# A change to a kernel

A Trainium2 kernel in raw Bass. Each change is traced through the code before it is run; then its result is given, and at the end why.

## The inputs

From the reference program:

~~~python
D_MODEL = 1024
BATCH = 1
SEQ = 1024
DEPTH = 1
DEC_BATCH = 1
DEC_SEQ = 32
PAST_LEN = 512
CHUNK = 64
D_PLE = 256
D_MIX = D_MODEL
D_A = D_MIX // 4
H_A = 4
GMLP_CHUNK = 128
D_B = D_MIX // 4
CONV_W = 3
D_C = D_MIX // 2
H_C = 4
DV_C = D_C // H_C
DK_C = DV_C // 2
GATE_RANK = 16
GATE_TAU = 16.0
D_FF = 2816
EPS = 1e-6
SPLIT_SIZES = (D_A, D_A, D_B, D_B, D_B, H_C * DK_C, H_C * DK_C, D_C, D_C, GATE_RANK)
P_TOT = sum(SPLIT_SIZES)
SPLIT_IDX = tuple(int(s) for s in np.cumsum(SPLIT_SIZES)[:-1])
kernel_name = "hybrid_streaming_gmlp_conv_gla_step"
_drawn_inputs = setup_inputs
def setup_inputs(seed: int = 0) -> dict:
    key = jax.random.key(seed)
    ks = jax.random.split(key, 32)
    def nrm(k, shape, scale=1.0):
        return jax.random.normal(k, shape, jnp.float32) * scale
    def gain(k, shape):
        return 1.0 + 0.05 * jax.random.normal(k, shape, jnp.float32)
    return {
        "x_prompt": nrm(ks[0], (BATCH, SEQ, D_MODEL)),
        "x_sample": nrm(ks[1], (DEC_BATCH, DEC_SEQ, D_MODEL)),
        "p_prompt": nrm(ks[2], (DEPTH, BATCH, SEQ, D_PLE)),
        "p_sample": nrm(ks[3], (DEPTH, DEC_BATCH, DEC_SEQ, D_PLE)),
        "state_conv": nrm(ks[4], (DEPTH, DEC_BATCH, CONV_W - 1, D_B)),
        "state_gla": nrm(ks[5], (DEPTH, DEC_BATCH, H_C, DK_C, DV_C), 0.5),
        "norm_ffn1": gain(ks[6], (DEPTH, D_MODEL)),
        "w_ffn1_gate": nrm(ks[7], (DEPTH, D_MODEL, D_FF), D_MODEL ** -0.5),
        "w_ffn1_up": nrm(ks[8], (DEPTH, D_MODEL, D_FF), D_MODEL ** -0.5),
        "w_ffn1_down": nrm(ks[9], (DEPTH, D_FF, D_MODEL), D_FF ** -0.5),
        "norm_mix": gain(ks[10], (DEPTH, D_MODEL)),
        "w_in": nrm(ks[11], (DEPTH, D_MODEL, P_TOT), D_MODEL ** -0.5),
        "w_s": nrm(ks[12], (DEPTH, H_A, GMLP_CHUNK, GMLP_CHUNK), GMLP_CHUNK ** -0.5),
        "b_s": 1.0 + 0.01 * jax.random.normal(ks[13], (DEPTH, H_A, GMLP_CHUNK), jnp.float32),
        "conv_w": nrm(ks[14], (DEPTH, CONV_W, D_B), CONV_W ** -0.5),
        "w_gate2": nrm(ks[15], (DEPTH, GATE_RANK, H_C * DK_C), GATE_RANK ** -0.5),
        "b_gate2": nrm(ks[16], (DEPTH, H_C * DK_C), 0.1),
        "gla_norm": gain(ks[17], (DEPTH, D_C)),
        "w_o": nrm(ks[18], (DEPTH, D_MIX, D_MODEL), D_MIX ** -0.5),
        "norm_ffn2": gain(ks[19], (DEPTH, D_MODEL)),
        "w_ffn2_gate": nrm(ks[20], (DEPTH, D_MODEL, D_FF), D_MODEL ** -0.5),
        "w_ffn2_up": nrm(ks[21], (DEPTH, D_MODEL, D_FF), D_MODEL ** -0.5),
        "w_ffn2_down": nrm(ks[22], (DEPTH, D_FF, D_MODEL), D_FF ** -0.5),
        "norm_ple": gain(ks[23], (DEPTH, D_MODEL)),
        "w_ple_gate": nrm(ks[24], (DEPTH, D_MODEL, D_MODEL), D_MODEL ** -0.5),
        "w_ple_proj": nrm(ks[25], (DEPTH, D_PLE, D_MODEL), D_PLE ** -0.5),
        "final_norm": gain(ks[26], (D_MODEL,)),
    }
def setup_inputs(seed=0):
    import zlib
    import numpy as np
    out = dict(_drawn_inputs(seed))
    spreads = {}
    factors = {'b_s': 8.0, 'gla_norm': 3.966, 'norm_ffn2': 3.879, 'norm_ple': 8.0}
    for name, (base, spread) in spreads.items():
        noise = np.random.default_rng([zlib.crc32(name.encode()), seed]).standard_normal(out[name].shape)
        drawn = base * np.exp(spread * noise) if base else spread * noise
        out[name] = __import__('jax').numpy.asarray(drawn.astype(out[name].dtype))
    for name, factor in factors.items():
        out[name] = (out[name] * factor).astype(out[name].dtype)
    return out
~~~

## The kernel

This version passes the check below. Parts that the changes do not touch are left out, as marked.

~~~python
from contextlib import ExitStack
import concourse.bass as bass
from concourse import mybir
P = 128
F32 = mybir.dt.float32
F32R = mybir.dt.float32r
ALU = mybir.AluOpType
ACT = mybir.ActivationFunctionType
def hybrid_trunk(nc, a, o):
    (y_prompt, y_sample, conv_prompt, gla_prompt, conv_sample, gla_sample, v_sample) = o
    depth, batch, seq, d_ple = a["p_prompt"].shape
    _, dec_batch, dec, d = a["x_sample"].shape[0:1] + a["x_sample"].shape[0:1] + a["x_sample"].shape[1:]
# ... lines 13 to 15 left out
    KT = d // P
# ... lines 17 to 20 left out
    NTILE = seq // P
# ... lines 22 to 50 left out
            for _ in range(PAIRS):
                for _ in range(2):
                    take_unit(take(SET_A))
                    take_unit(take(SET_B, counted=False))
                for _ in range(2):
                    tiles = [take((SET_A, SET_B)[j % 2]) for j in range(4)]
                    take_unit(tiles[3])
        def down(self, j, pair=PAIRS - 1):
            return j % 2, (self.a, self.b)[j % 2] + STEP * pair + 2 + j // 2
    ffn1 = Ffn()
    g_gl = take(SET_A)
    u_gl = take_unit(g_gl)
    g_va = [take(SET_B), take(SET_A)]
    u_va = [take_unit(g) for g in g_va]
    g_z = [take(SET_B), take(SET_A)]
    g_qkv = [take((SET_B, SET_A)[i % 2]) for i in range(8)]
    u_qkv = [take_unit(g) for g in g_qkv]
    g_big = [take(SET_A) for _ in range(NTILE + 1)]
    u_big = [take_unit(g) for g in g_big]
    g_r = g_big[NTILE:] + [take((SET_B, SET_A)[i % 2]) for i in range(3)]
    u_r = u_big[NTILE:] + [take_unit(g) for g in g_r[1:]]
    g_wo = [take((SET_A, SET_B)[j % 2]) for j in range(KT)]
    u_wo = [take_unit(g) for g in g_wo]
    ffn2 = Ffn()
    g_gate = [take(SET_A) for _ in range(KT)]
    g_proj = [take(SET_B, counted=False) for _ in range(KT)]
# ... lines 77 to 83 stand in the diff
    NROUND = 3
    N_STATE_OUT = 9
    N_MIX_IN = GL_ROWS // rank + heads + 2
    def at_step(value, i, add=STEP):
        return value + add * i
    def used_up(n, i=0):
        if isinstance(i, int):
            n, i = n + STEP * i, 0
            return done[n - 2]
        s, count = done[n - 2 + STEP]
        return s, count - STEP + STEP * i
    ctx = ExitStack()
    with ctx:
        base = (nc.sbuf_base + 63) // 64 * 64
        top = [base]
        def at(name, shape, dt=F32, offset=None):
            n = 4
            for s in shape[1:]:
                n *= s
            if offset is None:
                offset = top[0]
                top[0] += (n + 31) // 32 * 32
            return nc.alloc_sbuf_tensor_at(name, shape, dt, offset=offset)
        x = at("x", [P, KT, T])
        late = x
        xh = at("xh", [P, KT, T], F32R)
        xl = at("xl", [P, KT, T], F32R)
        wst = [at(f"wst{b}", [P, KT, P]) for b in range(2)]
        wh = [at(f"wh{b}", [P, KT, P], F32R) for b in range(2)]
        wl = [at(f"wl{b}", [P, KT, P], F32R) for b in range(2)]
# ... lines 114 to 118 left out
        cols = at("cols", [P, 48])
# ... lines 120 to 156 left out
        decay = at("decay", [P, NPAIR, 2 * NTILE + 1])
        w2 = at("w2", [P, 2 * P])
        ln = at("ln", [P, 16])
        keep_hi = at("keep_hi", [P, P])
        keep_lo = at("keep_lo", [P, P])
        top[0] = max(top[0], ffn_end)
        assert top[0] <= nc.sbuf_usable_end, (top[0], nc.sbuf_usable_end)
        gl = mix[0:GL_ROWS, V_, :]
        gl_parts = at("gl_parts", [P, T], F32R, offset=st_a.manual_sbuf_range[0])[0:GL_ROWS]
        w2_parts = at("w2_parts", [P, 2 * P], F32R, offset=v_n.manual_sbuf_range[0])[0:GL_ROWS]
        ws_in = st_q
        reset = acc
        flat = mix[:].rearrange("p a b -> p (a b)")
        ZW = T + 4
        zp = flat[:, 0:2 * ZW].rearrange("p (c t) -> p c t", c=2)
        cacc = flat[:, 2 * ZW:3 * ZW - 2]
        diag_o = st_a[:].rearrange("p a b -> p (a b)")[:, 0:T]
        r_gate = at("r_gate", [P, T], offset=ke_n.manual_sbuf_range[0])
        osq = acc
        assert ke_n.manual_sbuf_range[0] + T * 4 <= a_t.manual_sbuf_range[1] and 3 * ZW <= 4 * T
        ps = ctx.enter_context(nc.psum_tensor("ps", [P, 8, 512], F32))
        SETS = (0, 3)
        x_dram = nc.dram_tensor("x_spill", [P, KT, T], F32).ap()
        def sem(name):
            return ctx.enter_context(nc.semaphore(name))
# ... lines 182 to 187 stand in the diff
        ones_set = sem("ones_set")
        mask_set = sem("mask_set")
        small_in = sem("small_in")
        gain_in = sem("gain_in")
        x_in = [sem(f"x_in{i}") for i in range(NTILE + 1)]
        rows_t = sem("rows_t")
        cols_set = sem("cols_set")
        xt_full = sem("xt_full")
        xt_dve = sem("xt_dve")
        xt_act = sem("xt_act")
        x_sq = sem("x_sq")
        xh_used = sem("xh_used")
        xg_hi = sem("xg_hi")
        xg_lo = sem("xg_lo")
        sq_set = sem("sq_set")
        sq_added = sem("sq_added")
        rs_cols = sem("rs_cols")
        rms_set = sem("rms_set")
        inv_set = sem("inv_set")
        diag_set = sem("diag_set")
        r_full = sem("r_full")
        r_set = sem("r_set")
        g_silu = sem("g_silu")
        g_silu_r = sem("g_silu_r")
        h_set = sem("h_set")
# ... lines 213 to 313 left out
        X_BANKS = [(3, 5, 1)[t % 3] if t < TILE_ENDS[1] else (3, 5)[t % 2] for t in range(NTILE)] + [7]
# ... lines 315 to 319 left out
        def rows_of(t):
            return slice(t * P, min(t * P + P, T))
        def rank_parts(b, m):
            return wh[b][:, :, 0:GL_ROWS].rearrange("p k (c m r) -> p k c m r", c=3, m=2)[:, :, :, m, :]
        def rank_columns(b):
            return wst[b][:, :, 0:rank].unsqueeze(2).broadcast_to([P, KT, 3, rank])
        def wait_copied(eng, n):
            by_act = sum(t < n for t in BY_ACT)
# ... lines 328 to 335 left out
        def fin_row(t):
            return slice(0, P) if t < NTILE else slice(P - dec, P)
# ... lines 338 to 341 left out
        row_of, n_rows = {}, 0
        for name, n in ROWS:
            row_of[name] = n_rows
            n_rows += n
        assert n_rows <= 48
        GAIN = [row_of[n] for n in ("norm_ffn1", "norm_mix", "norm_ffn2", "norm_ple")]
        def gain(norm, j):
            return cols[:, GAIN[norm] + j:GAIN[norm] + j + 1]
# ... lines 350 to 357 left out
        def _(sp):
            def load(n, src, i=0, dst=None):
                b = n % 2
                if not (isinstance(i, int) and n + STEP * i < 2):
                    sp.wait_ge(w_lo, at_step(n - 1, i))
                sp.dma_start(wst[b][:] if dst is None else dst, src).then_inc(w_landed[b], 16)
            def column_tile(w, cs):
                return w[0, :, cs].rearrange("(k p) n -> p k n", p=P)
            def load_pair(f, wg, wu, wd, i, loaded=0):
# ... lines 367 to 370 left out
                for half in range(2):
                    n = f.unit + 4 + half
                    src = wd[0, bass.ds(i * 2 * P, 2 * P), half * 4 * P:(half + 1) * 4 * P]
                    load(n, src.rearrange("(k p) n -> p k n", p=P), i,
                         wst[n % 2][:].rearrange("p (k q) n -> p k (q n)", k=2))
            ffn_w1 = (a["w_ffn1_gate"], a["w_ffn1_up"], a["w_ffn1_down"])
            ffn_w2 = (a["w_ffn2_gate"], a["w_ffn2_up"], a["w_ffn2_down"])
            def load_row(name, n, signal):
                v = a[name][0] if name != "state_conv" else a[name][0, 0]
                v = v.rearrange("w (c p) -> (w c) p", p=P) if len(v.shape) == 2 else \
                    v.rearrange("(c p) -> c p", p=P)
                sp.dma_start(rows[row_of[name]:row_of[name] + n, :], v).then_inc(signal, 16)
            def load_x(t):
                if t < NTILE:
                    sp.dma_start(xin[:, t, :], a["x_prompt"][0, t * P:t * P + P, :]).then_inc(x_in[t], 16)
                else:
                    sp.dma_start(xin_s[0:dec, :], a["x_sample"][0]).then_inc(x_in[t], 16)
            load_x(0)
            load_row(*ROWS[0], gain_in)
            for t in range(1, TILE_ENDS[0]):
                load_x(t)
            load(ffn1.unit, column_tile(ffn_w1[0], slice(0, P)))
            for t in range(TILE_ENDS[0], TILE_ENDS[1]):
                load_x(t)
            for name, n in ROWS[1:]:
                load_row(name, n, small_in)
# ... lines 397 to 402 stand in the diff
            load(u_gl, column_tile(a["w_in"], slice(COL_GL, COL_GL + rank)),
                 dst=wst[u_gl % 2][:, :, 0:rank])
            tiles = [COL_VA, COL_VA + 1, COL_Q, COL_Q + 1, COL_K, COL_K + 1, COL_V, COL_V + 1,
                     COL_V + 2, COL_V + 3] + [COL_B + i for i in range(6)] + [COL_U, COL_U + 1] + \
                    [COL_R + i for i in range(heads)]
            for i, c in enumerate(tiles):
                load(u_va[0] + i, column_tile(a["w_in"], slice(c * P, c * P + P)))
                if i == 0:
                    for j in range(KT):
                        s, use = ffn1.down(j)
                        sp.wait_ge(free[s], released[s][use])
                        sp.dma_start(x_dram[:, j, :], x[:, j, :]).then_inc(spilled, 16)
                if i == 1:
                    sp.wait_ge(rs_cols, 1)
                    for m in range(GL_ROWS // rank):
                        sp.dma_start(w2[m * rank:m * rank + rank, :], a["w_gate2"][0]).then_inc(mix_in, 16)
                    for h in range(heads):
                        sp.dma_start(bias[64 * (h % 2):64 * (h % 2) + 64, h // 2, :],
                                     a["b_s"][0, h:h + 1, :].broadcast_to([64, P])).then_inc(mix_in, 16)
                    for e in range(2):
                        sp.dma_start(s_in[64 * e:64 * e + 64, :, :],
                                     a["state_gla"][0, 0].rearrange("(q e) k v -> e k q v", e=2)[e]
                                     ).then_inc(mix_in, 16)
                    sp.dma_start(ws_in[:], a["w_s"][0].rearrange("h i j -> i h j")).then_inc(ws_landed, 16)
            sp.wait_ge(s0_set, NTILE)
            sp.wait_ge(s1_set, NTILE + 1)
            sp.wait_ge(va_n_set, NTILE + 1)
            for dst, s in ((gla_prompt, s0), (gla_sample, s1)):
                for e in range(2):
                    sp.dma_start(dst[0, 0].rearrange("(q e) k v -> e k q v", e=2)[e],
                                 s[64 * e:64 * e + 64, :, :]).then_inc(state_out, 16)
            sp.dma_start(v_sample[0, 0], va_n[0:dec, :]).then_inc(state_out, 16)
            sp.wait_ge(z_set, 2)
            with nc.allow_non_contiguous_dma("two columns of z a stream, 1024 numbers in all"):
                for c in range(2):
                    for dst, end in ((conv_prompt, seq + 2), (conv_sample, ZW)):
                        sp.dma_start(dst[0, 0][:, c * P:c * P + P].rearrange("w p -> p w"),
                                     zp[:, c, end - 2:end]).then_inc(state_out, 16)
            for j in range(KT):
                load(u_wo[j], column_tile(a["w_o"], slice(j * P, j * P + P)))
                if j == 0:
                    sp.wait_ge(ya_set, 2)
                    sp.wait_ge(yb_set, 2)
                    sp.wait_ge(spilled, 16 * KT)
                    sp.dma_start(x[:], x_dram).then_inc(reloaded, 16)
            load_pair(ffn2, *ffn_w2, 0)
            sp.wait_ge(y_lo, KT)
            sp.wait_ge(state_out, 16 * N_STATE_OUT)
            sp.dma_start(pnat[:, 0:NTILE, :], a["p_prompt"][0, 0].rearrange("(t p) c -> p t c", p=P)
                         ).then_inc(p_in, 16)
            sp.dma_start(pnat[0:dec, NTILE, :], a["p_sample"][0, 0]).then_inc(p_in, 16)
            sp.dma_start(wpst[:], a["w_ple_proj"][0].rearrange("(k p) n -> p k n", p=P)).then_inc(p_in, 16)
            with sp.Fori(1, PAIRS) as i:
                load_pair(ffn2, *ffn_w2, i)
            for j in range(KT):
                load(u_ple[j], column_tile(a["w_ple_gate"], slice(j * P, j * P + P)))
                if j == 0:
                    sp.wait_ge(p_copied, NROUND)
                    sp.dma_start(g_final, a["final_norm"].rearrange("(o n) -> o n", o=1)
                                 .broadcast_to([P, d])).then_inc(gf_in, 16)
            for t in range(NTILE + 1):
                sp.wait_ge(fin_set, t + 1)
                if t < NTILE:
                    sp.dma_start(y_prompt[0, t * P:t * P + P, :], y_out(t)).then_inc(outs[t % 4], 16)
                else:
                    sp.dma_start(y_sample[0], y_out(t)[P - dec:P]).then_inc(outs[t % 4], 16)
            for b in range(4):
                sp.wait_ge(outs[b], 16 * len(range(b, NTILE + 1, 4)))
            sp.wait_ge(state_out, 16 * N_STATE_OUT)
        @block.gpsimd
        def _(pool):
            def add_squares(norm):
                for j in range(1, KT):
                    pool.wait_ge(sq_set, KT * (norm - 1) + j + 1)
                    if j > 1:
                        pool.wait_ge(sq_added, (KT - 1) * (norm - 1) + j - 1)
                    pool.tensor_tensor(acc[:], acc[:], sq[:, j % 2, :], ALU.add).then_inc(sq_added, 1)
            def silu_times_r(n_silu, n_h):
                pool.wait_ge(g_silu, n_silu)
                if n_h is not None:
                    pool.wait_ge(h_set, n_h)
                pool.tensor_tensor(sr[:], sg[:], r[:], ALU.mult).then_inc(g_silu_r, 1)
            def ffn_pairs(before):
                def pair(i):
                    n = before + i
                    first = isinstance(n, int) and n == 0
                    silu_times_r(n * 2 + 1, None if first else n * (1 + NB))
                    silu_times_r(n * 2 + 2, n * (1 + NB) + 1)
                pair(0)
                with pool.Fori(1, PAIRS) as i:
                    pair(i)
            pool.memset(ones[:], 1.0).then_inc(ones_set, 1)
            pool.memset(eps[:], EPS).then_inc(ones_set, 1)
            pool.memset(ident[:], 0.0).then_inc(ones_set, 1)
            pool.wait_ge(ones_set, 3)
# ... lines 498 to 504 stand in the diff
            pool.memset(reset[:], 1.0).then_inc(reset_set, 1)
            pool.wait_ge(reset_set, 1)
            pool.memset(reset[:].rearrange("p (b n) -> p b n", n=dec)[:, 0:T // dec:L // dec, 0:1], 0.0
                        ).then_inc(reset_set, 1)
            for m, big in ((keep_hi, 3e38), (keep_lo, -3e38)):
                pool.memset(m[:], big).then_inc(mask_set, 1)
            pool.wait_ge(mask_set, 2)
            for m in (keep_hi, keep_lo):
                pool.memset(m[0:L, L:P], 0.0).then_inc(mask_set, 1)
            pool.wait_ge(mask_set, 4)
            for m in (keep_hi, keep_lo):
                pool.affine_select(out=m[:], in_=m[:], compare_op=ALU.is_ge, fill=0.0, base=0,
                                   pattern=[[1, P]], channel_multiplier=-1).then_inc(mask_set, 1)
            pool.wait_ge(ws_landed, 16)
            pool.memset(ws_in[0:L, :, L:P], 0.0).then_inc(ws_masked, 1)
            pool.memset(ke_n[:], 0.0).then_inc(zeroed, 1)
            pool.memset(s0[:], 0.0).then_inc(zeroed, 1)
            for c in range(NPAIR):
                pool.wait_ge(e_pos, c + 1)
                pool.tensor_copy(decay[:, c, 0:2 * NTILE], mix[:, Q_ + c, L - 1:seq:L])
                pool.tensor_copy(decay[:, c, 2 * NTILE:2 * NTILE + 1], mix[:, Q_ + c, T - 1:T]
                                 ).then_inc(decay_set, 1)
                pool.wait_ge(decay_set, c + 1)
                pool.tensor_tensor(mix[:, Q_ + c, :], mix[:, Q_ + c, :], r[:], ALU.mult).then_inc(e_r, 1)
                pool.wait_ge(e_neg, c + 1)
# ... lines 530 to 547 left out
            for c in range(2):
                pool.memset(zp[:, c, 0:2], 0.0)
                first = row_of["state_conv"] + c
                pool.tensor_copy(zp[:, c, seq + 2:seq + 4], cols[:, first:first + 3:2])
# ... lines 552 to 581 left out
                pool.tensor_tensor(x[:, j, :], x[:, j, :], h32[:], ALU.add).then_inc(x_added, 1)
        @block.scalar
        def _(act):
            def split_hi(n, i=0, width=P):
                b = n % 2
                act.wait_ge(w_landed[b], 16 * (n // 2 + 1 + STEP // 2 * i))
                wait_used(act, n, i)
                if width == rank:
                    act.activation(rank_parts(b, 0), rank_columns(b), ACT.Copy).then_inc(w_hi, 1)
                else:
                    act.activation(wh[b][:], wst[b][:], ACT.Copy).then_inc(w_hi, 1)
            def x_square(t):
                w = P if t < NTILE else dec
                src = xin[:, t, :] if t < NTILE else xin_s[0:dec, :]
                act.wait_ge(x_in[t], 16)
                if t > 0:
                    act.wait_ge(x_sq, t)
                act.activation(sg[0:w, 0:d], src, ACT.Square, accum_out=ss[0:w, t:t + 1]).then_inc(x_sq, 1)
            def x_hi(norm, j):
                act.activation(xh[:, j, :], x[:, j, :], ACT.Copy, scale=gain(norm, j)).then_inc(xg_hi, 1)
            def square(norm, j):
                if j == 0 and norm > 1:
                    act.wait_ge(rs_cols, norm - 1)
                if j > 2:
                    act.wait_ge(sq_added, (KT - 1) * (norm - 1) + j - 2)
                act.activation(acc[:] if j == 0 else sq[:, j % 2, :], x[:, j, :], ACT.Square
# ... lines 608 to 614 stand in the diff
                else:
                    act.wait_ge(rs_cols, norm)
                    sums_ = ps[:, 6, :]
                act.activation(rcol[:, 0:NTILE], sums_[:, 0:NTILE], ACT.Sqrt, bias=eps[:], scale=1.0 / d)
                act.activation(rcol[0:dec, NTILE:NTILE + 1], sums_[0:dec, NTILE:NTILE + 1], ACT.Sqrt,
                               bias=eps[0:dec], scale=1.0 / d).then_inc(rms_set, 1)
            def norm_copies(norm):
                act.wait_ge(r_full, 2 * norm + 1)
                act.activation(r[:, 0:seq].rearrange("p (b n) -> p b n", b=2), ps[:, 6:8, :], ACT.Copy
                               ).then_inc(r_set, 1)
                act.wait_ge(r_full, 2 * norm + 2)
                act.activation(r[:, seq:T], ps[:, 6, 0:dec], ACT.Copy).then_inc(r_set, 1)
            def silu(f, q, i, k):
                act.wait_ge(free[SET_A], at_step(released[SET_A][f.a + q], i))
                if not (isinstance(k, int) and k == 0):
                    act.wait_ge(g_silu_r, k)
                act.activation(sg[:], tg[:], ACT.Silu).then_inc(g_silu, 1)
            def h_part(n, q, cols_):
                act.wait_ge(h_set, n)
                act.activation(hh[:, q, cols_], h32[:, cols_], ACT.Copy).then_inc(h_hi, 1)
            def ffn(f, before, norm, extra=None):
                def pair(i, first=False, last=False):
                    n = f.unit
                    k = before + i
                    split_hi(n + 1, i)
# ... lines 640 to 645 left out
                    silu(f, 0, i, 2 * k)
                    if not first:
                        split_hi(n + 2, i)
                    h_part((1 + NB) * k + 1, 0, slice(0, T))
                    split_hi(n + 3, i)
                    silu(f, 1, i, 2 * k + 1)
                    split_hi(n + 4, i)
                    for blk in range(NB):
                        h_part((1 + NB) * k + 2 + blk, 1, slice(blk * TB, blk * TB + TB))
                    split_hi(n + 5, i)
                    for j in range(KT if last else 0):
                        if j == KT // 2:
                            split_hi(n + 6, i, rank if norm == 0 else P)
                        s, use = f.down(j)
                        act.wait_ge(free[s], released[s][use])
                        square(norm + 1, j)
                        x_hi(norm + 1, j)
                    if not last:
                        split_hi(n + 6, i)
                return pair
            def p_copies():
                for g in range(NROUND):
                    act.wait_ge(p_full, g + 1)
                    w = min(4 * P, T - 4 * P * g)
                    act.activation(p_t[:, :, 4 * P * g:4 * P * g + w], ps[:, 6:8, 0:w], ACT.Copy
# ... lines 671 to 677 stand in the diff
                        act.wait_ge(xt_full, t + 1)
                        act.activation(x[:, :, rows_of(t)], x_ps(t)[:, :, 0:rows_of(t).stop - t * P],
                                       ACT.Copy).then_inc(xt_act, 1)
                copied = TILE_ENDS[blk]
                if blk == 0:
                    split_hi(ffn1.unit)
                    act.wait_ge(cols_set, 1)
                wait_copied(act, copied)
# ... lines 686 to 693 stand in the diff
                pair(i)
            pair(PAIRS - 1, last=True)
            split_hi(u_va[0])
            norm_roots(1)
            split_hi(u_va[1])
            norm_copies(1)
            act.wait_ge(mix_in, 16 * N_MIX_IN)
            act.activation(w2_parts, w2[0:GL_ROWS, :], ACT.Copy).then_inc(w2_set, 1)
            act.wait_ge(free[g_gl[0]], released[g_gl[0]][g_gl[1]])
            act.activation(gl_parts, gl, ACT.Copy).then_inc(gl_set, 1)
            split_hi(u_qkv[0])
            for c in range(NPAIR):
                s, use = g_z[c]
                act.wait_ge(full[s], use + 1)
                act.activation(mix[:, KE + c, :].rearrange("p (b n) -> p b n", b=NB), banks(s), ACT.Abs,
                               bias=cols[:, row_of["b_gate2"] + c:row_of["b_gate2"] + c + 1]
                               ).then_inc(z_abs, 1)
                act.wait_ge(z_abs, c + 1)
                act.activation(mix[:, KE + c, :], mix[:, KE + c, :], ACT.Exp, scale=-1.0).then_inc(z_exp, 1)
                act.wait_ge(z_exp, c + 1)
                act.activation(mix[:, KE + c, :], mix[:, KE + c, :], ACT.Ln, bias=ones[:, 0:1]
                               ).then_inc(z_log, 1)
                if c == 0:
                    split_hi(u_qkv[1])
            split_hi(u_qkv[2])
# ... lines 719 to 727 left out
            def mixers(p, e, w=P):
# ... lines 729 to 743 left out
                act.activation(wh[n % 2][:], wst[n % 2][:], ACT.Copy).then_inc(w_hi, 1)
# ... lines 745 to 767 left out
            def conv_first(c):
# ... lines 769 to 772 left out
                act.activation(cacc, zp[:, c, 0:ZW - 2], ACT.Copy, scale=cols[:, tap:tap + 1]
# ... lines 774 to 847 left out
            def last_sigmoid(blk):
                cs = slice(blk * TB, blk * TB + TB)
# ... lines 850 to 878 left out
        def _(dve):
            def split_lo(n, i=0, width=P):
                b = n % 2
                dve.wait_ge(w_hi, at_step(n + 1, i))
                if width == rank:
                    dve.tensor_tensor(rank_parts(b, 1), rank_columns(b), rank_parts(b, 0).bitcast(F32),
                                      ALU.subtract).then_inc(w_lo, 1)
                else:
                    dve.tensor_tensor(wl[b][:], wst[b][:], wh[b][:].bitcast(F32), ALU.subtract
                                      ).then_inc(w_lo, 1)
            def x_lo(norm, j):
                dve.wait_ge(xg_hi, xg_before(norm) + j + 1)
                dve.scalar_tensor_tensor(xl[:, j, :], x[:, j, :], gain(norm, j), xh[:, j, :].bitcast(F32),
                                         ALU.mult, ALU.subtract).then_inc(xg_lo, 1)
# ... lines 893 to 906 left out
            def ffn(f, before, norm):
                def pair(i, first=False, last=False):
# ... lines 909 to 917 left out
                    def h_lo_part(m, q, cs):
                        dve.wait_ge(h_hi, nh + m)
                        dve.tensor_tensor(hl[:, q, cs], h32[:, cs], hh[:, q, cs].bitcast(F32),
                                          ALU.subtract).then_inc(h_lo, 1)
# ... lines 922 to 934 left out
                    h_lo_part(1, 0, slice(0, T))
                    scale_gate(1)
                    split_lo(n + 4, i)
                    for blk in range(NB):
                        cs = slice(blk * TB, blk * TB + TB)
# ... lines 940 to 946 left out
                                          ).then_inc(h_set, 1)
                        h_lo_part(2 + blk, 1, cs)
                    split_lo(n + 5, i)
                    for j in range(KT):
                        if j == (KT - 2 if last else KT // 2):
                            split_lo(n + 6, i, rank if last and norm == 0 else P)
                        s = j % 2
                        dve.wait_ge(full[s], at_step((f.a, f.b)[s] + 3 + j // 2, i))
                        if i is not None and not first:
                            dve.wait_ge(free[s], at_step(released[s][f.down(j, 0)[1]] - RELEASES[s], i,
                                                         RELEASES[s]))
                        dve.scalar_tensor_tensor(blocks(x[:, j, :]), banks(s), 0.5, blocks(x[:, j, :]),
                                                 ALU.mult, ALU.add).then_inc(free[s], 1)
                        if last and j > 0:
                            x_lo(norm + 1, j - 1)
                    if last:
                        x_lo(norm + 1, KT - 1)
                return pair
            copied = 0
            for blk in range(NB):
                for t in range(copied, TILE_ENDS[blk]):
                    if t not in BY_ACT:
                        dve.wait_ge(xt_full, t + 1)
                        dve.tensor_copy(x[:, :, rows_of(t)], x_ps(t)[:, :, 0:rows_of(t).stop - t * P]
                                        ).then_inc(xt_dve, 1)
# ... lines 972 to 981 stand in the diff
                    dve.wait_ge(xg_hi, KT * blk + j + 1)
                    if blk == 0 and j == 0:
# ... lines 984 to 990 stand in the diff
                pair(i)
            pair(PAIRS - 1, last=True)
            def result(use):
                s, u = use
                dve.wait_ge(full[s], u + 1)
                return banks(s)
            def keep(use, slot):
                src = result(use)
                dve.tensor_tensor(blocks(mix[:, slot, :]), src, blocks(r[:]), ALU.mult
                                  ).then_inc(free[use[0]], 1)
            split_lo(u_va[0])
            finish_norm(1)
            split_lo(u_va[1])
            dve.wait_ge(r_set, 4)
            s, use = g_gl
            dve.wait_ge(full[s], use + 1)
            dve.tensor_tensor(blocks(gl), banks(s)[0:GL_ROWS], blocks(r[0:GL_ROWS]), ALU.mult
                              ).then_inc(free[s], 1)
            dve.wait_ge(w2_set, 1)
            rows_ = slice(2 * GLW, 3 * GLW)
            dve.tensor_tensor(w2_parts[rows_], w2[rows_, :], w2_parts[rows_].bitcast(F32), ALU.subtract
                              ).then_inc(w2_low, 1)
            dve.wait_ge(gl_set, 1)
            rows_ = slice(GLW, 2 * GLW)
            dve.tensor_tensor(gl_parts[rows_], gl[rows_], gl_parts[rows_].bitcast(F32), ALU.subtract
                              ).then_inc(gl_low, 1)
            split_lo(u_qkv[0])
            def z_min(c):
                s, use = g_z[c]
                dve.wait_ge(z_abs, c + 1)
                dve.tensor_scalar(blocks(mix[:, K_ + c, :]), banks(s),
                                  cols[:, row_of["b_gate2"] + c:row_of["b_gate2"] + c + 1], 0.0,
# ... lines 1023 to 1031 left out
            for c in range(NPAIR):
# ... lines 1033 to 1035 left out
                dve.tensor_tensor(mix[:, K_ + c, :], mix[:, K_ + c, :], mix[:, KE + c, :], ALU.subtract
# ... lines 1037 to 1068 left out
            def mixers(p, e, w=P):
# ... lines 1070 to 1074 left out
                dve.wait_ge(w_hi, n + 1 + 2 * p)
                dve.tensor_tensor(wl[n % 2][:], wst[n % 2][:], wh[n % 2][:].bitcast(F32), ALU.subtract
                                  ).then_inc(w_lo, 1)
# ... lines 1078 to 1087 left out
                for m in range(nblk):
                    rs = slice(L * m, min(L * m + L, w))
# ... lines 1090 to 1097 left out
                dve.tensor_scalar(va_n[0:w, :], va, ln[0:w, 6:7], ln[0:w, 9:10], ALU.subtract, ALU.mult
# ... lines 1099 to 1159 left out
            def o_norm(h):
                g = cols[:, row_of["gla_norm"] + h:row_of["gla_norm"] + h + 1]
# ... lines 1162 to 1168 left out
            def conv(c):
                dve.wait_ge(conv_begun, c + 1)
                for m in range(1, 3):
# ... lines 1172 to 1174 left out
                    dve.scalar_tensor_tensor(cacc, zp[:, c, m:m + ZW - 2], cols[:, tap:tap + 1], cacc,
                                             ALU.mult, ALU.add).then_inc(conv_acc, 1)
            def y_part(k):
                dve.wait_ge(y_hi, k + 1)
                dve.tensor_tensor(xl[:, k, :], y_of(k), xh[:, k, :].bitcast(F32), ALU.subtract
# ... lines 1180 to 1223 left out
            dve.tensor_tensor(wpl[:], wpst[:], wph[:].bitcast(F32), ALU.subtract).then_inc(wp_lo, 1)
# ... lines 1225 to 1227 left out
            for c in range(2):
                dve.wait_ge(p_hi, c + 1)
                dve.tensor_tensor(hl[:, c, :], p_t[:, c, :], hh[:, c, :].bitcast(F32), ALU.subtract
# ... lines 1231 to 1249 left out
            def last_gate_scaled(blk):
                cs = slice(blk * TB, blk * TB + TB)
# ... lines 1252 to 1256 left out
            def last_tile_added(blk):
                cs = slice(blk * TB, blk * TB + TB)
# ... lines 1259 to 1292 left out
        def _(pe):
# ... lines 1294 to 1309 left out
            def project(n, s, i=0, ready=None, hooks={}, by_block=None, tell_used=False):
                pe.wait_ge(w_lo, at_step(n + 1, i))
                b = n % 2
                def tile(k, blks):
                    return three_passes(lambda blk: ps[:, SETS[s] + blk, 0:TB], wh[b][:, k, :],
                                        wl[b][:, k, :], xh[:, k, :], xl[:, k, :], blks, k == 0, k == KT - 1)
# ... lines 1316 to 1335 left out
                    last = pe.matmul(ps[0:w, 6, c0 + t:c0 + t + 1], column_sums[:, t * P:t * P + w], ones[:, 0:1],
                                     start=True, stop=True)
                last.then_inc(signal, 1)
            def spread(dg, signal):
                for m in range(2):
                    last = pe.matmul(ps[:, 6 + m, :], ones[:], dg[:, m * 512:m * 512 + 512],
                                     start=True, stop=True)
                last.then_inc(signal, 1)
            def spread_sample(dg, signal):
                pe.matmul(ps[:, 6, 0:dec], ones[0:dec, :], dg[0:dec, seq:T], start=True, stop=True
                          ).then_inc(signal, 1)
            def norm_sums(norm):
                sums(acc, sq_added, (KT - 1) * norm, rs_cols)
            def norm_spread(norm):
                pe.wait_ge(diag_set, norm + 1)
                spread(diag, r_full)
            def norm_spread_sample(norm):
                pe.wait_ge(r_set, 2 * norm + 1)
                spread_sample(diag, r_full)
            def ffn(f, before, norm, last_hooks={}):
                def pair(i, first=False, last=False):
                    k = before + i
                    nh = (1 + NB) * k
                    n = f.unit
                    if not (first and norm == 0):
                        wait_free(SET_A, f.a, i)
# ... lines 1362 to 1368 stand in the diff
                    wait_free(SET_A, f.a + 1, i)
                    project(n + 2, SET_A, i)
                    pe.wait_ge(h_set, nh + 1)
                    project(n + 3, SET_B, i, by_block=True)
                    for j in range(KT):
                        s = j % 2
                        if j % 4 == 0:
                            pe.wait_ge(w_lo, at_step(n + 5 + j // 4, i))
                        if j == 1:
                            pe.wait_ge(h_set, nh + 1 + NB)
                        else:
                            wait_free(s, (f.a, f.b)[s] + 2 + j // 2, i)
                        b = (n + 4 + j // 4) % 2
                        def down(q, blks):
                            m = q * 4 + j % 4
                            return three_passes(lambda blk: ps[:, SETS[s] + blk, 0:TB], wh[b][:, m, :],
                                                wl[b][:, m, :], hh[:, q, :], hl[:, q, :], blks,
                                                q == 0, q == 1)
                        if j == 0:
                            pe.wait_ge(h_lo, nh + 1)
                        last_mm = down(0, range(NB))
                        if j == 0:
                            for blk in range(NB):
                                pe.wait_ge(h_lo, nh + 2 + blk)
                                last_mm = down(1, (blk,))
                        else:
                            last_mm = down(1, range(NB))
                        last_mm.then_inc(full[s], 1)
                return pair
            def x_tile(t):
                pe.wait_ge(x_in[t], 16)
                if t == NTILE:
                    pe.wait_ge(cols_set, 2)
                earlier = [u for u in range(t) if X_BANKS[u] == X_BANKS[t]]
                if earlier:
                    wait_copied(pe, earlier[-1] + 1)
                w = P if t < NTILE else dec
                src = xin[:, t, :] if t < NTILE else xin_s[0:dec, :]
                for j in range(KT):
                    last = pe.transpose(x_ps(t)[:, j, 0:w], src[:, j * P:j * P + P], ident[0:w, 0:w])
                last.then_inc(xt_full, 1)
            def rows_as_columns(n):
                pe.transpose(ps[:, 7, 0:n], rows[0:n, :], ident[0:n, 0:n]).then_inc(rows_t, 1)
            pe.wait_ge(ones_set, 1)
            for _ in range(7):
                pe.matmul(ps[:, 7, 0:P], ones[:], ones[:], start=True, stop=True)
            pe.wait_ge(ones_set, 4)
            x_tile(0)
            pe.wait_ge(gain_in, 16)
            rows_as_columns(KT)
# ... lines 1419 to 1431 stand in the diff
                    last = three_passes(lambda blk: ps[:, blk, 0:TB], wh[0][:, k, :], wl[0][:, k, :],
                                        xh[:, k, :], xl[:, k, :], (blk,), k == 0, k == KT - 1)
            last.then_inc(full[SET_A], 1)
            wait_copied(pe, NTILE + 1)
            pair = ffn(ffn1, 0, 0)
            pair(0, first=True)
            with pe.Fori(1, PAIRS - 1) as i:
                pair(i)
            pair(PAIRS - 1, last=True)
            def project_rank(n, s):
                pe.wait_ge(w_lo, n + 1)
                for k in range(KT):
                    pe.wait_ge(xg_lo, xg_before(1) + k + 1)
                    for x_ in (xh, xl):
                        for blk in range(NB):
                            last = pe.matmul(ps[0:GL_ROWS, SETS[s] + blk, 0:TB], wh[n % 2][:, k, 0:GL_ROWS],
                                             x_[:, k, blk * TB:blk * TB + TB],
                                             start=k == 0 and x_ is xh, stop=k == KT - 1 and x_ is xl)
                    if k == KT - 1:
                        last.then_inc(full[s], 1)
                    if k == 6:
                        norm_sums(1)
            wait_free(*g_gl)
            project_rank(u_gl, SET_A)
            wait_free(*g_va[0])
# ... lines 1457 to 1477 left out
            def mixers(p, e, w=P):
# ... lines 1479 to 1519 left out
                pe.wait_ge(w_lo, n + 1 + 2 * p)
                pe.wait_ge(free[SET_A], released[SET_A][g_big[0][1]] - 1 + t)
                def beside(ks):
                    for k in ks:
                        last = three_passes(lambda blk: ps[:, blk, 0:TB], wh[b][:, k, :], wl[b][:, k, :],
# ... lines 1525 to 1527 left out
                beside((0, 1, 2))
# ... lines 1529 to 1546 left out
                beside((3, 4, 5))
# ... lines 1548 to 1562 left out
                beside((6, 7))
# ... lines 1564 to 1636 left out
            pe.wait_ge(w_lo, n + 1)
            for blk in range(NB):
                for k in range(KT):
# ... lines 1640 to 1642 left out
                    last = three_passes(lambda blk: ps[:, 2 * blk, 0:TB], wh[n % 2][:, k, :], wl[n % 2][:, k, :],
# ... lines 1644 to 1684 left out
~~~

## The check

Each version is built for the chip and then run in the instruction-level simulator with its race detector on. The run must end, and the outputs must be finite and agree with the reference within bounds. A version can fail by a data race, a semaphore race, a deadlock, NaN or inf, wrong values, a read of memory that it has not written, or a refusal by the build. The simulator fills memory that was never written with NaN and refuses most reads of bytes that still belong to an earlier tile. The race detector takes semaphore waits and drains, with what follows from them, as order. Queue order serves between TensorE's matmuls and transposes, except in the row-tile case below; on another engine it does not order a compute instruction's write after an earlier compute instruction's read, whatever the distance. It also counts as data races, when nothing orders them, two engines on one PSUM bank and 32-partition quadrant, reads included; two matmuls from different row tiles of one tiling mode into one bank and quadrant; and two Pool instructions in which different Q7 cores both read or both write the same 16 partitions, the cores being counted from each operand's start partition. A wait on an engine's compute instruction covers its earlier compute instructions. Most reads of SBUF or PSUM bytes last written under another tensor's name are refused, padding included.

## Change 1, to the kernel above

~~~diff
--- before.py
+++ after.py
@@ -77,7 +77,7 @@
     FIN_TILES = [range(0, TB // P), range(TB // P, 2 * TB // P), range(2 * TB // P, NTILE + 1)]
     u_ple = [take_unit(g) for g in g_gate]
     TILE_ENDS = [-(-(b + 1) * TB // P) for b in range(NB)]
-    BY_ACT = [1, 3, 5, 7]
+    BY_ACT = [1, 3, 5, 6, 7]
     def xg_before(norm):
         return KT * (norm + NB - 1) if norm > 0 else 0
     RELEASES = (STEP, STEP - 2)
@@ -182,6 +182,7 @@
         w_landed = [sem(f"w_landed{b}") for b in range(2)]
         w_hi = sem("w_hi")
         w_lo = sem("w_lo")
+        w_lo_pool = sem("w_lo_pool")
         full = [sem("full_a"), sem("full_b")]
         free = [sem("free_a"), sem("free_b")]
         up_block = sem("up_block")
@@ -397,6 +398,7 @@
             for t in range(TILE_ENDS[1], NTILE + 1):
                 load_x(t)
             load(ffn1.unit + 1, column_tile(ffn_w1[1], slice(0, P)))
+            sp.wait_ge(w_lo_pool, 1)
             load_pair(ffn1, *ffn_w1, 0, loaded=1)
             with sp.Fori(1, PAIRS) as i:
                 load_pair(ffn1, *ffn_w1, i)
@@ -498,7 +500,9 @@
             pool.affine_select(out=ident[:], in_=ident[:], compare_op=ALU.not_equal, fill=1.0, base=0,
                                pattern=[[-1, P]], channel_multiplier=1).then_inc(ones_set, 1)
             pool.wait_ge(w_hi, 1)
-            pool.tensor_tensor(wl[0][:], wst[0][:], wh[0][:].bitcast(F32), ALU.subtract).then_inc(w_lo, 1)
+            half = slice(0, KT // 2)
+            pool.tensor_tensor(wl[0][:, half], wst[0][:, half], wh[0][:, half].bitcast(F32), ALU.subtract
+                               ).then_inc(w_lo_pool, 1)
             ffn_pairs(0)
             add_squares(1)
             pool.wait_ge(rs_cols, 1)
@@ -608,7 +612,7 @@
                                ).then_inc(sq_set, 1)
             def norm_roots(norm):
                 if norm == 0:
-                    for t in range(TILE_ENDS[0] + 1, NTILE + 1):
+                    for t in range(TILE_ENDS[0], NTILE + 1):
                         x_square(t)
                     act.wait_ge(x_sq, NTILE + 1)
                     sums_ = ss
@@ -671,7 +675,7 @@
                                    ).then_inc(p_copied, 1)
             for t in range(TILE_ENDS[0]):
                 x_square(t)
-            copied, squared = 0, TILE_ENDS[0]
+            copied = 0
             for blk in range(NB):
                 for t in range(copied, TILE_ENDS[blk]):
                     if t in BY_ACT:
@@ -686,8 +690,6 @@
                 cs = slice(blk * TB, blk * TB + TB)
                 for j in range(KT):
                     act.activation(xh[:, j, cs], x[:, j, cs], ACT.Copy, scale=gain(0, j)).then_inc(xg_hi, 1)
-                if blk == 1:
-                    x_square(squared)
             pair = ffn(ffn1, 0, 0)
             pair(0, first=True)
             with act.Fori(1, PAIRS - 1) as i:
@@ -972,10 +974,12 @@
                     if t == 0:
                         dve.wait_ge(rows_t, 1)
                         dve.tensor_copy(cols[:, 0:KT], ps[:, 7, 0:KT]).then_inc(cols_set, 1)
-                    if t == TILE_ENDS[1]:
-                        dve.wait_ge(rows_t, 2)
-                        dve.tensor_copy(cols[:, KT:n_rows], ps[:, 7, KT:n_rows]).then_inc(cols_set, 1)
                 copied = TILE_ENDS[blk]
+                if blk == 0:
+                    dve.wait_ge(w_hi, 1)
+                    half = slice(KT // 2, KT)
+                    dve.tensor_tensor(wl[0][:, half], wst[0][:, half], wh[0][:, half].bitcast(F32),
+                                      ALU.subtract).then_inc(w_lo, 1)
                 wait_copied(dve, copied)
                 cs = slice(blk * TB, blk * TB + TB)
                 for j in range(KT):
@@ -984,7 +988,9 @@
                         dve.wait_ge(cols_set, 1)
                     dve.scalar_tensor_tensor(xl[:, j, cs], x[:, j, cs], gain(0, j), xh[:, j, cs].bitcast(F32),
                                              ALU.mult, ALU.subtract).then_inc(xg_lo, 1)
-            dve.wait_ge(w_lo, 1)
+                    if (blk, j) == (1, 4):
+                        dve.wait_ge(rows_t, 2)
+                        dve.tensor_copy(cols[:, KT:n_rows], ps[:, 7, KT:n_rows]).then_inc(cols_set, 1)
             pair = ffn(ffn1, 0, 0)
             pair(0, first=True)
             with dve.Fori(1, PAIRS - 1) as i:
@@ -1362,7 +1368,7 @@
                         project(n, SET_A, i, (xg_lo, xg_before(norm)) if first else None,
                                 {6: lambda: norm_sums(norm)} if first else last_hooks if last else {})
                     wait_free(SET_B, f.b, i)
-                    at_k = (5, 6) if norm == 0 else (2, 5)
+                    at_k = (6, 7) if norm == 0 else (2, 5)
                     project(n + 1, SET_B, i, None,
                             {at_k[0]: lambda: norm_spread(norm), at_k[1]: lambda: norm_spread_sample(norm)}
                             if first else {})
@@ -1419,13 +1425,14 @@
             for t in range(1, TILE_ENDS[1] - 1):
                 x_tile(t)
             pe.wait_ge(w_lo, 1)
-            beside = {(0, 3): TILE_ENDS[1] - 1, (1, 2): TILE_ENDS[1], (1, 4): TILE_ENDS[1] + 1, (1, 7): NTILE}
+            pe.wait_ge(w_lo_pool, 1)
+            beside = {(0, 3): TILE_ENDS[1] - 1, (1, 1): TILE_ENDS[1], (1, 2): TILE_ENDS[1] + 1, (1, 6): NTILE}
             for blk in range(NB):
                 for k in range(KT):
                     pe.wait_ge(xg_lo, KT * blk + k + 1)
                     if (blk, k) in beside:
                         x_tile(beside[blk, k])
-                    if (blk, k) == (1, 1):
+                    if (blk, k) == (1, 0):
                         pe.wait_ge(small_in, 16 * (len(ROWS) - 1))
                         pe.wait_ge(cols_set, 1)
                         rows_as_columns(n_rows)
~~~

### Trace

1. Hunks in diff order.
 - `BY_ACT` gains tile 6, so its PSUM-to-`x` copy moves from DVE to ACT (`xt_act`, `xt_dve`).
 - New semaphore `w_lo_pool`.
 - SP waits on `w_lo_pool` before `load_pair(ffn1, ..., 0, loaded=1)`.
 - Pool's split of unit 0 shrinks to k 0..3 and signals `w_lo_pool`.
 - `norm_roots(0)` squares from `TILE_ENDS[0]`; the square after block 1 goes, with `squared`.
 - DVE takes k 4..7 of unit 0 in block 0, signalling `w_lo`; the second `cols` copy moves to after (1, 4); `dve.wait_ge(w_lo, 1)` goes.
 - PE: `at_k` becomes (6, 7); PE also waits on `w_lo_pool`; `beside` and the second `rows_as_columns` move earlier.

2. Numbers. T = 1024 + 32 = 1056, and with NB = 3, TB = 352. `TILE_ENDS` = [3, 6, 9], NTILE = 8, KT = 8. `X_BANKS` = 3, 5, 1, 3, 5, 1, 3, 5, 7. A prompt tile is 8 x 128 fp32, two banks; tile 8 is 256 fp32, one bank. The projection beside it uses `ps[:, blk, 0:TB]`, banks 0, 1, 2.

3. Does the copy accounting hold with tile 6 on ACT? ACT copies 1, 3, 5, 6, 7 and DVE copies 0, 2, 4, 8. `wait_copied` computes `by_act = sum(t < n for t in BY_ACT)`; its wait lines are left out, but the count follows the list. For n = 4, two by ACT and two by DVE; n = 5, 2 and 3; n = 6, 3 and 3; n = 9, 5 and 4. Both engines copy in rising t, so each count names the intended tiles. In block 2 DVE's `wait_copied(dve, 9)` precedes its reads of `x[:, j, 704:1056]`, which include ACT's tile 6. ACT waits likewise before its own reads.

4. Who writes `wl[0]` before PE reads it? Pool writes k 0..3 after `pool.wait_ge(w_hi, 1)`; DVE writes k 4..7 after `dve.wait_ge(w_hi, 1)`. PE has `pe.wait_ge(w_lo, 1)` and `pe.wait_ge(w_lo_pool, 1)` ahead of the block loop. The halves are 0..3 and 4..7, disjoint and complete. The operands keep F32 inputs and an F32R output in SBUF, as in `split_lo`, so either engine may run them.

5. Could anything overwrite `wst[0]` or `wh[0]` while Pool still reads? Load 2 waits `w_lo >= 1`, which now proves only DVE's half. The added `sp.wait_ge(w_lo_pool, 1)` stands before `load_pair`, and load 1, issued ahead of it, goes to `wst[1]`. ACT's `split_hi(2)` waits `w_landed[0] >= 32`, which follows that DMA and therefore Pool's read. DVE's rewrite of `wl[0]` waits `w_hi >= 3`, behind the same chain. Pool's buffers are covered.

6. Was the removed `dve.wait_ge(w_lo, 1)` needed to separate increments? It kept Pool's increment ahead of DVE's later ones. Now the first increment is DVE's own, followed by `split_lo(1)` making 2, and so on; unit n still gives n + 1. The Trainium skill describes VectorE's queue as strict FIFO. Neither `w_lo` nor `w_lo_pool` can be met by a foreign increment.

7. Can the start deadlock? DVE in block 0 copies tiles 0 and 2, then needs `w_hi` 1. ACT gives it in block 0 after copying tile 1 and waiting for `w_landed[0]`, whose load was issued by SP early. PE supplies tiles 0..4: tile 3 waits for tile 0 (DVE) and tile 4 for tile 1 (ACT), neither behind `w_lo`. Pool reaches its split after its ident work. SP blocks on `w_lo_pool` only after all x tiles, rows and loads 0 and 1 are issued. No cycle.

8. PE's moved transposes.
 - (0, 3): tile 5 into banks 1, 2, unchanged; block 1 writes bank 1 after `xg_lo >= 9`, which DVE reaches past `wait_copied(dve, 6)`.
 - (1, 0): `rows_as_columns(n_rows)` into bank 7 after `small_in` and `cols_set >= 1`, so DVE's first bank-7 read is over.
 - (1, 1): tile 6 into banks 3, 4; the last earlier user is tile 3, n = 4.
 - (1, 2): tile 7 into banks 5, 6; last earlier user tile 4, n = 5. DVE copies tile 4 before its block-1 subtractions.
 - (1, 6): tile 8 into bank 7, behind `cols_set >= 2`.

9. Does the moved `cols` copy meet tile 8 in bank 7 or stall? DVE increments `xg_lo` to 13 at (1, 4), waits `rows_t >= 2`, copies `ps[:, 7, KT:n_rows]`, and signals `cols_set` 2. PE gave `rows_t` 2 at (1, 0), needing only `xg_lo` 9. PE's tile 8 needs `xg_lo` 15 and `cols_set` 2; both come without tile 8. DVE and PE on bank 7 are thus ordered both ways, as the skill's PSUM page demands for one bank and quadrant.

10. Are `cols` 8 and up ready for later readers? ACT in block 2 waits for `xt_dve` 4, DVE's copy of tile 8, which follows the `cols` copy through `xt_full` 9 and `cols_set` 2. The concurrent subtractions read only `gain(0, j)`, columns 0..7, disjoint from the write.

11. ACT's squares. Tiles 0, 1, 2 run first, then 3..8 in `norm_roots(0)`; each waits `x_sq >= t`, and the total is 9 as `act.wait_ge(x_sq, NTILE + 1)` asks. Is `xin[:, 3, :]` still intact? Its allocation is left out, but tiles 4..8 were already read there, and the printed writes between block 1 and that call go to `x`, `xh`, `xl`, `wh`, `wl` and Pool's constants. The chain `sr`, `tg`, `diag`, `h32` starts after `rms_set`. `squared` has no other printed use.

12. `at_k` = (6, 7). `norm_spread` waits `diag_set` 1 and `norm_spread_sample` waits `r_set` 1; the latter needs `r_full` 1 from the former, kept in order. They write banks 6 and 7 while the projection is in SET_B's banks 3..5, after `wait_copied(pe, NTILE + 1)`. DVE and ACT reach the norm after unit 1's split, with no printed need for this projection's end. How `project` calls its hooks is left out; k = 7 is a valid trip of KT = 8, and the key 6 already works.

13. Forecast. The riskiest new access is Pool's read of `wst[0][:, 0:4]` against load 2, closed by `sp.wait_ge(w_lo_pool, 1)`; next is bank 7, closed by `pe.wait_ge(cols_set, 2)` in `x_tile`. The residue lies in the unprinted hook call and `xin` placement. A pass is expected.

Verdict before the run: it passes the check (chance of passing: 86 in 100).

### Result

The version passed the check.

## Why change 1 passed

A near version failed with a data race:

~~~text
RaceCondition: Single-core race (core 0)
WRITE(wst0_52) without proper synchronization with prior op READ(wst0_52) which is Pool instruction #10, but this WRITE is only synchronized with Pool instructions through #9. The current op is SDMA packets on HWDGE queue of SP (qSPDynamicHW) engines 0,1,2,3,4,5,6,7,8,9,10,11,12,13,14,15 (#19 on engine 0).
Prior Instruction I-408 :  PL TensorTensor wait:S[w_hi]>=1 out=[dt.float32r@wl0_56_set:[[1024, 128], [1, 512]]] in=[dt.float32@wst0_52_set:[[1024, 128], [1, 512]], dt.float32@wh0_54_set:[[1024, 128], [1, 512]]] op=AluOpType.subtract  update:S[w_lo_pool]++1
[cut]
~~~

From that version to this one:

~~~diff
--- before.py
+++ after.py
@@ -399,4 +399,5 @@
                 load_x(t)
             load(ffn1.unit + 1, column_tile(ffn_w1[1], slice(0, P)))
+            sp.wait_ge(w_lo_pool, 1)
             load_pair(ffn1, *ffn_w1, 0, loaded=1)
             with sp.Fori(1, PAIRS) as i:
~~~

Pool's `tensor_tensor` reads `wst[0][:, 0:4]` and signals `w_lo_pool`; DVE subtracts k 4..7 and signals `w_lo`. SP's load of unit 2 refills `wst[0]`, and `load` waits only `w_lo` >= 1. After the change that proves DVE's half done, not Pool's. `sp.wait_ge(w_lo_pool, 1)` ahead of `load_pair(ffn1, *ffn_w1, 0, loaded=1)` closes the gap. Load 1, issued before that wait, writes `wst[1]`.

In the kernel before the change, Pool did the whole split and itself made `w_lo` 1, so the wait in `load` covered its read.

The near version lacks only that SP line. Its message names `WRITE(wst0_52)` by SP's HWDGE queue against the `READ(wst0_52)` of I-408, a Pool TensorTensor over 512 elements a partition (4 x 128) that ends in `S[w_lo_pool]++1`. The write was ordered with Pool only through #9. The message gives no load number; likely it is unit 2, the first refill of `wst[0]`.

The deciding rule comes from the message and the code: a DMA that overwrites what another engine's compute instruction reads needs a wait that follows that read, and a semaphore from a third engine that never waited for that read does not supply it. The line also shields `wh[0]`: `split_hi(2)` waits `w_landed[0]` >= 32, which follows that DMA.

The trace in hindsight. Step 5 decided it and found the exact line.
Step 9 is false in "needing only `xg_lo` 9": that transpose also waits for `small_in` and `cols_set` >= 1, as step 8 says; neither depends on tile 8.
Step 11 is false in its list of printed writes, "`x`, `xh`, `xl`, `wh`, `wl` and Pool's constants": SP's loads also write `wst`, and DVE writes `cols`.
Steps 3, 11 and 12 rested partly on left-out lines: the waits in `wait_copied`, the placement of `xin`, the norm code and the hook call in `project`. The pass settles those doubts for the simulator; it settles nothing about a chip.

To carry over. When one engine's work on a staging buffer is divided between two engines with separate semaphores, check that the DMA that refills the buffer waits for both readers.
